# A change to a kernel

A Trainium2 kernel in raw Bass. Each change is traced through the code before it is run; then its result is given, and at the end why.

## The inputs

From the reference program:

~~~python
D_MODEL = 2048
BATCH = 1
SEQ = 512
DEPTH = 1
CONV_WIDTH = D_MODEL // 2
CONV_KERNEL = 31
N_HEADS = 8
HEAD_DIM = D_MODEL // (4 * N_HEADS)
V_DIM = 2 * HEAD_DIM
ATTN_WIDTH = N_HEADS * V_DIM
QK_WIDTH = 2 * N_HEADS * HEAD_DIM
Q_BLOCK = 128
NORM_EPS = 1e-6
SPLITS = (CONV_WIDTH, CONV_WIDTH, CONV_WIDTH, QK_WIDTH, QK_WIDTH, ATTN_WIDTH, ATTN_WIDTH, D_MODEL, D_MODEL)
IN_WIDTH = 3 * CONV_WIDTH + 2 * QK_WIDTH + 2 * ATTN_WIDTH + 2 * D_MODEL
_first_inputs = first_inputs
_narrow_inputs = first_inputs
CTX_LEN = 256
GRID_W = 64
D_MIX = D_MODEL
D_GDN = D_MIX // 2
D_RWKV = D_MIX - D_GDN
GDN_HEAD = 128
GDN_HEADS = D_GDN // GDN_HEAD
RWKV_HEAD = 64
RWKV_HEADS = D_RWKV // RWKV_HEAD
CONV_K = 5
CHUNK = 64
LORA_W = 96
LORA_A = 96
EPS = 1e-6
GN_EPS = 64e-5
GDN_COLS = 4 * D_GDN + 4 * GDN_HEADS
RWKV_SHIFT_COLS = 3 * D_RWKV + 2 * LORA_W + 2 * LORA_A
RWKV_COLS = RWKV_SHIFT_COLS + D_RWKV
IN_COLS = GDN_COLS + RWKV_COLS
_first_inputs_2 = second_inputs
def setup_inputs(seed=0):
    out = dict(first_inputs(seed))
    for name, value in second_inputs(seed + 1).items():
        if name != "x":
            out[name + "_2"] = value
    return out
def setup_inputs(seed=0):
    import zlib
    import numpy as np
    out = dict(_drawn_inputs(seed))
    spreads = {}
    factors = {'gdn_a_log_2': 2.824,
     'gdn_norm_g_2': 2.85,
     'rwkv_k_k_2': 2.701,
     'rwkv_gn_g_2': 2.968,
     'rwkv_gn_b_2': 3.024}
    for name, (base, spread) in spreads.items():
        noise = np.random.default_rng([zlib.crc32(name.encode()), seed]).standard_normal(out[name].shape)
        drawn = base * np.exp(spread * noise) if base else spread * noise
        out[name] = jnp.asarray(drawn.astype(out[name].dtype))
    for name, factor in factors.items():
        out[name] = (out[name] * factor).astype(out[name].dtype)
    return out
~~~

## The kernel

This version passes the check below. Parts that the changes do not touch are left out, as marked.

~~~python
import math
from contextlib import ExitStack
import numpy as np
import concourse.bass as bass
from concourse import mybir
F32 = mybir.dt.float32
F32R = mybir.dt.float32r
ALU = mybir.AluOpType
ACT = mybir.ActivationFunctionType
AX = mybir.AxisListType
P = 128
D = 2048
# ... lines 13 to 21 left out
CK = 31
# ... lines 23 to 28 left out
NCH = TA // C
NCC = TC // C
# ... lines 31 to 35 left out
GW = 1024
# ... lines 37 to 40 left out
SYS = NCH * (RH + GH)
BATCH = NCH * GH
class Link:
    def __init__(self, eng, sem):
        self.eng, self.sem, self.base, self.n, self.i, self.per = eng, sem, 0, 0, None, 0
    def __call__(self, ins):
        ins.then_inc(self.sem, 1)
        self.n += 1
        at = self.base + self.n
        self.eng.wait_ge(self.sem, at if self.i is None else self.i * self.per + at)
    def enter(self, i, per):
        self.base, self.n, self.i, self.per = self.base + self.n, 0, i, per
    def leave(self, times):
        assert self.n == self.per, f"the body signals {self.n} times, not {self.per}"
        self.base, self.n, self.i = self.base + times * self.per, 0, None
# ... lines 56 to 80 left out
CT = CW // P
PAD = CK - 1
TILES_HEAD = 6
# ... lines 84 to 127 left out
    link(nc.gpsimd.affine_select(out=k.ident[:], in_=k.ident[:], compare_op=ALU.not_equal, fill=1.0,
                                 base=0, pattern=[[-1, P]], channel_multiplier=1))
# ... lines 130 to 136 left out
        link(nc.gpsimd.affine_select(out=m, in_=m, compare_op=ALU.is_ge, fill=0.0, base=-strict,
                                     pattern=[[sign, C]], channel_multiplier=-sign))
# ... lines 139 to 144 left out
class Opening:
# ... lines 146 to 149 left out
    def __init__(self, nc, st, k, x, w, c, vectors, xs, hT):
# ... lines 151 to 163 left out
        names = ("c_in", "zeroed", "act_ok", "vec_in", "pick_ok", "mm", "taken", "cols", "cols_ok", "squared", "var", "root", "normed", "tr",
                 "out", "high", "low", "chain", "achain", "pchain")
# ... lines 166 to 184 left out
    def squares(self, act_e):
        link = Link(act_e, self.s["achain"])
# ... lines 187 to 209 left out
    def normalise(self, dve):
        nc, link = self.nc, Link(dve, self.s["chain"])
# ... lines 212 to 218 left out
        self.link = link
    def columns(self, dve, b):
# ... lines 221 to 224 left out
        for part in range(2):
            self.link(nc.vector.tensor_tensor(self.sc[:, part, ks], self.ps_c[:, part, ks], self.vec[:, part, ks], ALU.add))
# ... lines 227 to 245 left out
    def turn_columns(self, pe, i):
        b, part = divmod(i, 2)
        if i == 0:
            pe.wait_ge(self.s["pick_ok"], 1)
        if part == 0 and b > 0:
            pe.wait_ge(self.s["cols_ok"], b)
        pe.wait_ge(self.s["taken"], i + 1)
        for j in range(4):
            last = self.nc.tensor.matmul(self.ps_c[:, part, 4 * b + j:4 * b + j + 1], self.sums[:, i % 2, j * P:(j + 1) * P], self.pick[:],
                                         start=True, stop=True)
        last.then_inc(self.s["cols"], 1)
    def turn(self, pe, b):
        if b == 0:
            pe.wait_ge(self.k.ident_ok, 1)
        for kt in range(4 * b, 4 * b + 4):
            if b > 0:
                pe.wait_ge(self.s["out"], kt - 3)
            for t in range(TT):
                if kt == 0:
                    pe.wait_ge(self.s["normed"], t + 1)
                last = self.nc.tensor.matmul(self.ps_t[:, kt % 4, t * P:(t + 1) * P], self.xs[:, t, kt * P:(kt + 1) * P], self.k.ident[:],
                                             start=True, stop=True)
            last.then_inc(self.s["tr"], 1)
def opening(nc, k, a, proj, xs, hT):
    with Stage(nc, "open") as st:
        k.ident_ok = st.sem("ident_ok")
        m = Opening(nc, st, k, a["x"][0], a["w_ada_groups"], a["c_columns"], a["opening_vectors"], xs, hT)
        with nc.Block() as block:
# ... lines 274 to 281 left out
            def _(pool):
                m.clear(pool)
                build_constants(nc, pool, Link(pool, m.s["pchain"]), k)
            @block.tensor
            def _(pe):
                for i in range(2 * m.PAIRS):
                    for q in range(m.QUARTERS):
                        m.multiply(pe, m.QUARTERS * i + q)
                    if i % 2 == 0:
                        m.turn(pe, i // 2)
# ... lines 292 to 316 left out
class Conv:
    def __init__(self, nc, st, k, conv_w, conv_b, cn_g, cn_b, convT, room, scratch, ps):
# ... lines 319 to 324 left out
        self.sq = room
        self.cz = room
        self.mean, self.rstd = scratch
        names = ("loaded", "u_done", "gated", "sums", "mean_ok", "centred", "squared", "var", "root", "normed", "acted", "z_used", "chain")
# ... lines 329 to 335 left out
    def start(self, dve):
        self.link = Link(dve, self.s["chain"])
# ... lines 338 to 349 left out
    def taps_of(self, dve, proj, i, part):
        link, nc = self.link, self.nc
        acc, u = self.convT[:, i, :], self.up[:, i % 2]
        first, end = (1 + 5 * part if part else 0), min(CK, 6 + 5 * part)
        if part == 0:
# ... lines 355 to 357 left out
        for j in range(first, end):
# ... lines 359 to 362 left out
        if part == 5:
# ... lines 364 to 375 left out
        at = self.convT[:, 4 * half:4 * half + 4]
# ... lines 377 to 398 left out
        at = self.convT[:, 4 * half:4 * half + 4]
# ... lines 400 to 415 left out
class Attention:
    def __init__(self, nc, st, k, lams, subln_g, attnT, room):
# ... lines 418 to 425 left out
        self.sc = room[:, 0:4].rearrange("p (b m) n -> p b m n", b=2)
        self.aT = room[:, 4:8]
# ... lines 428 to 433 left out
        names = ("loaded", "dist_ok", "lam_a", "lam_v", "sc_done", "biased", "exped", "weights", "tr", "tr_out", "v_tr", "v_out",
                 "pv", "o_sq", "ms", "var", "root", "o_out", "chain", "achain", "pchain")
# ... lines 436 to 441 left out
    def distances(self, pool):
        nc, link = self.nc, Link(pool, self.s["pchain"])
# ... lines 444 to 447 left out
        link(nc.gpsimd.affine_select(out=self.dist[:], in_=self.dist[:], compare_op=ALU.is_ge, fill=-1e30, base=T - P,
                                     pattern=[[-1, 2 * T - P]], channel_multiplier=1))
        pool.sem_inc(self.s["dist_ok"], 1)
    def start_act(self, act_e):
        self.alink = Link(act_e, self.s["achain"])
# ... lines 453 to 455 left out
    def start(self, dve):
        nc, lam, lam_in = self.nc, self.lam, self.lam_in
        link = self.link = Link(dve, self.s["chain"])
# ... lines 459 to 546 left out
        nc, link, sc, stat = self.nc, self.link, self.sc, self.stat
# ... lines 548 to 558 left out
        nc, link, sc = self.nc, self.link, self.sc
# ... lines 560 to 572 left out
        nc, link = self.nc, self.link
        dve.wait_ge(self.s["root"], h + 1)
        at = self.attnT[:, h, :]
# ... lines 576 to 581 left out
class Modulator:
# ... lines 583 to 585 left out
    def __init__(self, nc, st, k, parts):
# ... lines 587 to 594 left out
        names = ("v_in", "v_ok", "v_act", "mm", "sums", "rows", "taken", "chain")
        self.s = {n: st.sem("m_" + n) for n in names}
        self.w_in, self.stored = st.sems("mw_in", 2), st.sem("mstored")
        self.blocks = [(w.rearrange("(g j p) c -> g p j c", p=P, j=self.GROUP), c, mod, rows)
                       for _, w, mod, rows, first, end in parts for c in range(first, end, self.COLS)]
# ... lines 600 to 607 left out
    def choose(self, dve):
        link = Link(dve, self.s["chain"])
# ... lines 610 to 621 left out
    def multiply(self, pe, m):
        if m == 0:
            pe.wait_ge(self.s["v_act"], 1)
        if m % 4 == 0 and m > 0:
            pe.wait_ge(self.s["rows"], m // 4)
# ... lines 627 to 639 left out
    def store(self, act_e, b):
        _, c, mod, rows = self.blocks[b]
# ... lines 642 to 644 left out
        self.nc.scalar.activation(self.row[:], self.ps[0:4, 1, :], ACT.Copy).then_inc(self.s["rows"], 1)
        act_e.wait_ge(self.s["rows"], b + 1)
        act_e.dma_start(mod[:, c:c + self.COLS], self.row[rows]).then_inc(self.stored, 16)
# ... lines 648 to 666 left out
def conv_at(n):
    i, part = divmod(n - 2, TILES_HEAD)
    return (i, part) if n >= 2 and i < CT else None
def front(nc, k, a, hT, proj, convT, attnT, p1, mod1, mod2):
    with Stage(nc, "front") as st:
        room = st.sb("room", [P, CT, T])
        proj.ps = st.ps("ps", [P, 2, BANK])
        attn = Attention(nc, st, k, (a["lam_q1"][0], a["lam_k1"][0], a["lam_q2"][0], a["lam_k2"][0]), a["subln_g"][0], attnT, room)
        conv = Conv(nc, st, k, a["conv_w"][0], a["conv_b"][0], a["cn_g"][0], a["cn_b"][0], convT, room, (attn.sq[:], attn.rstd[:]), attn.ps_m[:])
# ... lines 676 to 792 left out
class Merge:
    CT, UNITS, ROOM = CW // P, 2 * (D // P), 4
# ... lines 795 to 950 left out
class Middle:
    CT2 = TC // P
    TURN = 16
    def __init__(self, nc, st, k, w, a, mod1, mod2, x1, hT, hc, merged):
# ... lines 955 to 961 left out
        self.part = self.y[:, 2:4]
# ... lines 963 to 965 left out
        self.rows = st.sb("rows", [KT, 4, P])
# ... lines 967 to 972 left out
        names = ("gate_in", "gate_ok", "rows_in", "cols_tr", "cols_ok", "ctx_in", "c_sq", "c_var", "c_root", "c_normed", "c_tr", "c_out",
                 "c_high", "c_low", "squared", "var1", "root1", "x_in", "x1_ok", "sq2", "var2", "root2", "normed", "tr", "out", "high",
                 "low", "stored", "chain", "achain")
# ... lines 976 to 985 left out
    def load_gate(self, sp):
        first = 2 * D
        for to, row in ((self.gate[:], self.mod1[0, first:first + D]), (self.part[:, 0], self.a["b_ada"][0, first:first + D]),
                        (self.part[:, 1], self.a["g_post"][0])):
            sp.dma_start(to, row.partition_broadcast(P)).then_inc(self.s["gate_in"], 16)
    def load_rows(self, sp):
        sp.dma_start(self.vec[:], self.a["middle_vectors"]).then_inc(self.s["rows_in"], 16)
        for j in range(2):
            sp.dma_start(self.rows[:, 2 * j:2 * j + 2, :], self.mod2[j, 0:2 * D].rearrange("(s k n) -> k s n", s=2, k=KT)).then_inc(self.s["rows_in"], 16)
# ... lines 995 to 1007 left out
    def begin(self, dve):
        self.dlink = Link(dve, self.s["chain"])
    def make_gate(self, dve, part):
        if part == 0:
            dve.wait_ge(self.s["gate_in"], 48)
        self.link(self.nc.vector.tensor_tensor(self.gate[:], self.gate[:], self.part[:, part], (ALU.add, ALU.mult)[part]))
        if part == 1:
            dve.sem_inc(self.s["gate_ok"], 1)
    def turn_rows(self, pe):
        pe.wait_ge(self.s["rows_in"], 48)
        for j in range(4):
            last = self.nc.tensor.matmul(self.side[:, 0, j * KT:(j + 1) * KT], self.rows[:, j, :], self.k.ident[0:KT, 0:KT], start=True, stop=True)
# ... lines 1020 to 1029 left out
    def ctx_squares(self, act_e):
        act_e.wait_ge(self.s["ctx_in"], 16 * self.CT2)
        link = Link(act_e, self.s["achain"])
# ... lines 1033 to 1108 left out
        at = slice(t, t + 1)
# ... lines 1110 to 1112 left out
        at = slice(t, t + 1)
# ... lines 1114 to 1116 left out
        at = slice(t, t + 1)
# ... lines 1118 to 1122 left out
    def turn(self, pe):
        one = lambda kt, t: self.nc.tensor.matmul(self.turned(kt)[:, t * P:(t + 1) * P], self.x[:, t, kt * P:(kt + 1) * P], self.k.ident[:],
                                                  start=True, stop=True)
        for t in range(TT):
            pe.wait_ge(self.s["normed"], t + 1)
            for kt in range(8):
                last = one(kt, t)
                if t == TT - 1:
                    last.then_inc(self.s["tr"], 1)
        for kt in range(8, KT):
            pe.wait_ge(self.s["out"], kt - 7)
            for t in range(TT):
                last = one(kt, t)
            last.then_inc(self.s["tr"], 1)
# ... lines 1137 to 1150 left out
def middle(nc, k, a, mod1, mod2, x1, hT, hc, merged):
    with Stage(nc, "mid") as st:
# ... lines 1153 to 1155 left out
        with nc.Block() as block:
# ... lines 1157 to 1171 left out
            def _(pe):
# ... lines 1173 to 1179 left out
                m.turn(pe)
# ... lines 1181 to 1235 left out
class Closing:
    def __init__(self, nc, st, w, a, mod2, x1, out):
# ... lines 1238 to 1246 left out
        names = ("gate_in", "gain_in", "gate_ok", "z_in", "sum_ok", "squared", "weighed", "var", "root", "inv_ok", "stored", "chain")
        self.s = {n: st.sem("c_" + n) for n in names}
        self.done = st.sems("done", 2)
    def load(self, sp):
        first = 2 * D
        sp.dma_start(self.gate[:], self.mod2[0, first:first + D].partition_broadcast(P)).then_inc(self.s["gate_in"], 16)
        sp.dma_start(self.gain[:], self.a["b_ada_2"][0, first:first + D].partition_broadcast(P)).then_inc(self.s["gate_in"], 16)
# ... lines 1254 to 1287 left out
    def variance(self, dve):
        nc, link = self.nc, Link(dve, self.s["chain"])
# ... lines 1290 to 1372 left out
GATE_ROWS = 2 * 32
class Projection2:
# ... lines 1375 to 1400 left out
    def multiply(self, pe, n):
# ... lines 1402 to 1405 left out
        for h, first, end in ((self.h[0], 0, T), (self.h[1], T, TA)):
            if end > TILES2[n][3]:
                continue
            for kt in range(KT):
                for term, (x, y) in enumerate(TERMS):
                    last = self.nc.tensor.matmul(self.ps[0:width, n % 3, first:end], self.wb[:, n % 2, x, kt, 0:width],
# ... lines 1412 to 1414 left out
class DeltaGates:
    def __init__(self, nc, st, k, gT, dt_bias, a_log, room):
        self.nc, self.k, self.gT, self.sources, self.gx = nc, k, gT, (dt_bias, a_log), room
# ... lines 1418 to 1429 left out
    def start(self, dve):
        link = self.link = Link(dve, self.s["dchain"])
# ... lines 1432 to 1435 left out
    def take(self, act_e, proj):
        link = self.alink = Link(act_e, self.s["achain"])
# ... lines 1438 to 1444 left out
    def spread(self, pe, proj):
        pe.wait_ge(proj.ev, 1)
        pe.wait_ge(self.s["placed"], 1)
        for first, end in ((0, T), (T, TA)):
            last = self.nc.tensor.matmul(proj.ps[:, 0, first:end], self.place[:], self.flat[:, first:end], start=True, stop=True)
        last.then_inc(self.s["spread"], 1)
    def magnitude(self, dve, proj):
        nc, link, x, e = self.nc, self.link, self.gT[0:GATE_ROWS, :], self.gx[:, 0, :]
# ... lines 1453 to 1461 left out
    def series(self, dve, part):
        nc, link = self.nc, self.link
        x, (e, y, acc) = self.gT[0:GATE_ROWS, :], (self.gx[:, n, :] for n in range(3))
        if part == 0:
# ... lines 1466 to 1468 left out
        elif part == 1:
# ... lines 1470 to 1474 left out
        elif part == 2:
# ... lines 1476 to 1482 left out
    def add_up(self, dve, d):
        nc, link = self.nc, self.link
        RUN, RUNS = 16, C // 16
        rows = slice(32 * d, 32 * d + 32)
        v = self.gT[rows, :].rearrange("p (m n) -> p m n", n=RUN)
        at = lambda n, size: size - 1 - n if d else n
# ... lines 1489 to 1491 left out
        v = self.gT[rows, :].rearrange("p (c b n) -> p c b n", b=RUNS, n=RUN)
        before = self.gx[rows, 0, 0:NCH * RUNS].rearrange("p (c b) -> p c b", b=RUNS)
# ... lines 1494 to 1502 left out
class ShortConv:
    def __init__(self, nc, st, p2, conv_w, out):
# ... lines 1505 to 1508 left out
        self.s = {n: st.sem("cv_" + n) for n in ("loaded", "conv", "silu", "chain")}
# ... lines 1510 to 1517 left out
    def start(self, dve):
        self.link = Link(dve, self.s["chain"])
# ... lines 1520 to 1557 left out
class Shift:
    def __init__(self, nc, st, p2, mu):
# ... lines 1560 to 1563 left out
        self.s = {n: st.sem("mx_" + n) for n in ("loaded", "mixed", "chain", "tick")}
# ... lines 1565 to 1567 left out
    def start(self, pool):
        self.link = Link(pool, self.s["chain"])
# ... lines 1570 to 1585 left out
    def mix(self, pool, proj, n):
        nc, link, m, (_, col, _, w) = self.nc, self.link, MIX2.index(n), TILES2[n]
        tile, x, dx = (col - OFF_R) // P, self.x[:, m % 3], self.dx
        pool.wait_ge(proj.ev, TAKEN2[n + 1])
        for p, rows, q in self.pieces(tile):
            r = slice(p, p + rows)
            gx, gd = (y[r, 0:T].rearrange("p (a b) -> p a b", b=GRID) for y in (x, dx))
            sub = lambda to, a, b: link(nc.gpsimd.tensor_tensor(to, a, b, ALU.subtract))
            def neg(to, a):
                pool.sem_inc(self.s["tick"], 1)
# ... lines 1596 to 1616 left out
        pool.sem_inc(self.s["tick"], 1)
# ... lines 1618 to 1624 left out
class InverseNorms:
    ROWS = 2 * GH + RH
    GROUP = 4
    def __init__(self, nc, st, k, k_k, norms):
# ... lines 1629 to 1636 left out
        self.s = {n: st.sem("n_" + n) for n in ("loaded", "ready", "squared", "summed", "taken", "folded", "var", "root", "inv", "stored", "chain")}
    def load(self, sp):
        sp.dma_start(self.kk[:], self.k_k).then_inc(self.s["loaded"], 16)
    def start(self, dve):
        nc, at = self.nc, self.ROWS - 1
        link = self.link = Link(dve, self.s["chain"])
# ... lines 1643 to 1668 left out
    def add(self, pe, n):
# ... lines 1670 to 1678 left out
        for first, end, at, tiles in parts:
            for g in range(self.GROUP):
# ... lines 1681 to 1685 left out
                last = self.nc.tensor.matmul(self.ps[self.ROWS * g:self.ROWS * (g + 1), first:end], pick, self.sq[:, g, at:at + end - first],
# ... lines 1687 to 1691 left out
    def fold_groups(self, pe):
        pe.wait_ge(self.s["taken"], 1)
        for first, end in ((0, T), (T, TA)):
            last = self.nc.tensor.matmul(self.ps[0:self.ROWS, first:end], self.fold[:], self.sq[:, 0, first:end], start=True, stop=True)
# ... lines 1696 to 1727 left out
def second(nc, k, a, hT, hc, gates_scr, p2, norms, ahead):
    with Stage(nc, "in2") as st:
# ... lines 1730 to 1732 left out
        room = out[0:GATE_ROWS].rearrange("p a b -> p (a b)")[:, 0:3 * TA].rearrange("p (a b) -> p a b", b=TA)
        gates = DeltaGates(nc, st, k, gT, a["gdn_dt_bias_2"][0], a["gdn_a_log_2"][0], room)
# ... lines 1735 to 1834 left out
R_PARTS = (("home", C, R_AT + 2 * C, NCH), ("read", R_AT + 3 * C, C, T // C), ("turn", R_AT + 4 * C, 2 * C, NCH),
           ("mix", R_AT + 6 * C, 2 * C, T // C))
R_COLS = R_AT + 8 * C
class DeltaInputs:
    AT = 85120
    def __init__(self, st, p2, norms, gates_scr):
        self.p2, self.norms, self.gates_scr = p2, norms, gates_scr
        at = self.AT
# ... lines 1843 to 1847 left out
        self.g_in, self.n_in = st.sem("g_in"), st.sem("n_in")
        self.x_in, self.stored = st.sems("x_in", 3), st.sems("g_stored", 2)
    def load_common(self, sp):
        sp.dma_start(self.gT[:], self.gates_scr).then_inc(self.g_in, 16)
        sp.dma_start(self.inv[:], self.norms).then_inc(self.n_in, 16)
    def load(self, sp, i):
        for j, (x, width) in enumerate(((self.q, T), (self.k, TA), (self.v, TA))):
            rows = slice(i * P + j * GW, (i + 1) * P + j * GW)
            sp.dma_start(x[:, i % 3], self.p2[rows, 0:width]).then_inc(self.x_in[i % 3], 16)
# ... lines 1857 to 1859 left out
class DeltaPrep:
    ROWS = InverseNorms.ROWS
    def __init__(self, nc, st, k, given, g_scr, systems):
        self.nc, self.k, self.given, self.g_scr, self.systems = nc, k, given, g_scr, systems
# ... lines 1864 to 1891 left out
    def start(self, dve):
        nc, ident = self.nc, self.k.ident
        link = self.link = Link(dve, self.s["dchain"])
# ... lines 1895 to 1923 left out
    def scales(self, pe, i):
        if i == 0:
            pe.wait_ge(self.s["sel_ok"], 2)
            pe.wait_ge(self.given.n_in, 16)
# ... lines 1928 to 2006 left out
    def start_act(self, act_e):
        self.alink = Link(act_e, self.s["achain"])
# ... lines 2009 to 2026 left out
    def store(self, sp, i):
# ... lines 2028 to 2032 left out
        for d in range(2):
# ... lines 2034 to 2037 left out
            rows = self.systems[d, 0:NCH * GH, :].rearrange("(c h) (s t) -> h s c t", h=GH, t=C)
            sp.dma_start(rows[i:i + 1].rearrange("h s c t -> (h s) c t"),
                         self.nb[64 * d:64 * d + 64, u]).then_inc(self.stored[u], 16)
def delta_prep(nc, k, given, ahead, g_scr, systems):
    with Stage(nc, "gprep") as st:
        m = DeltaPrep(nc, st, k, given, g_scr, systems)
# ... lines 2044 to 2050 left out
                    if i == 4:
                        ahead.load_common(sp)
                    if i >= 5:
                        ahead.load(sp, i - 5)
            @block.tensor
            def _(pe):
                m.turn_gates(pe)
                for i in range(GH):
                    m.broadcast(pe, i, 0)
                    if i > 0:
                        m.turn_keys(pe, i - 1)
                    m.scales(pe, i)
                    m.broadcast(pe, i, 1)
                    m.products(pe, i)
                    m.turn_values(pe, i)
                m.turn_keys(pe, GH - 1)
            @block.scalar
            def _(act_e):
                m.start_act(act_e)
                for i in range(GH):
                    m.from_start(act_e, i, 0)
                    m.from_start(act_e, i, 1)
                    m.exponentials(act_e, i)
                    m.values_out(act_e, i)
            @block.vector
            def _(dve):
                m.start(dve)
                for i in range(GH):
                    m.differences(dve, i, 0)
                    if i == 0:
                        m.select(dve)
                    else:
                        m.tails(dve, i - 1)
                    m.scale_keys(dve, i)
                    m.heads(dve, i, 0)
                    m.differences(dve, i, 1)
                    m.hold(dve, i)
                    m.heads(dve, i, 1)
                    m.weights(dve, i)
                m.tails(dve, GH - 1)
HC = C // 2
BLOCK = HC * C + HC
class Solver:
    AT = 85120
# ... lines 2095 to 2100 stand in the diff
        self.rows = self.n[:, 0:C * C]
def substitute(ops, link, m, d, steps):
    y = m.n.rearrange("p (b r) -> p b r", r=BLOCK)[:, :, 0:HC * C].rearrange("p b (i j) -> p b i j", j=C)
    if steps.start == 0:
        link(ops.memset(m.rows[:, 0:C * C:C + 1], 2.0))
    for step in steps:
        j = HC - 1 - step if d else step
        a, after = (slice(j, HC), slice(0, j)) if d else (slice(0, j + 1), slice(j + 1, HC))
        na, ni = step + 1, HC - 1 - step
        t = m.tmp[:, 0:2 * na * ni].rearrange("p (b x y) -> p b x y", b=2, y=ni)
        link(ops.tensor_tensor(t, y[:, :, a, j:j + 1].to_broadcast([BATCH, 2, na, ni]),
                               y[:, :, j:j + 1, after].to_broadcast([BATCH, 2, na, ni]), ALU.mult))
        link(ops.tensor_tensor(y[:, :, a, after], y[:, :, a, after], t, ALU.subtract))
def turn(eng, ops, link, m, d):
    eng.sem_inc(m.tick, 1)
    link(ops.memset(m.rows[:, 0:C * C:C + 1], 1.0))
    full = m.rows.rearrange("p (i j) -> p i j", j=C)
    lo, hi = slice(0, HC), slice(HC, C)
    near, far = (hi, lo) if d else (lo, hi)
    flip = lambda x: x.rearrange("p i j -> p j i")
    link(ops.tensor_copy(full[:, far, near], flip(full[:, near, far])))
    link(ops.tensor_copy(full[:, near, far], flip(full[:, near, near])))
def rows_of(systems, batch, d):
    return systems[d, batch * BATCH:(batch + 1) * BATCH, :]
SPLIT = 20
def begin(nc, pool, link, m, systems, batch, d, before):
    pool.dma_start(m.rows, rows_of(systems, batch, d)).then_inc(m.n_in, 16)
    pool.wait_ge(m.n_in, before * 16 + 16)
    substitute(nc.gpsimd, link, m, d, range(0, SPLIT))
def end(nc, pool, link, m, systems, batch, d):
    substitute(nc.gpsimd, link, m, d, range(SPLIT, HC - 1))
    turn(pool, nc.gpsimd, link, m, d)
    pool.sem_inc(m.tick, 1)
    pool.dma_start(rows_of(systems, batch, d), m.rows).then_inc(m.y_out, 16)
STEPS = [(T // C + i, NCH - 1 - i, False) for i in range(NCC)] + [(i, T // C - 1 - i, True) for i in range(T // C)]
def quarter(half, d):
    r = HC * d
    own = slice(64 * half + r, 64 * half + r + HC)
    other = slice(64 * half + HC - r, 64 * half + C - r)
    return own, other, slice(HC - r, C - r), slice(r, r + HC)
class RwkvInputs:
    AT = 179424
    def __init__(self, st, p2, norms, w_up, a_up, vectors):
        self.p2, self.norms, self.ups, self.vectors = p2, norms, (w_up, a_up), vectors
        at = self.AT
# ... lines 2146 to 2152 left out
        self.r, self.k, self.v = ([y[:, first:end] for y in x] for first, end in ((0, T), (T, T + TA), (T + TA, T + 2 * TA)))
# ... lines 2154 to 2161 left out
    def load(self, sp, i):
        u = i % 3
        rows = lambda at: slice(at + i * P, at + (i + 1) * P)
        sp.dma_start(self.r[u], self.p2[rows(OFF_R), 0:T]).then_inc(self.x_in[u], 16)
        sp.dma_start(self.k[u], self.p2[rows(OFF_R + GW), :]).then_inc(self.x_in[u], 16)
        sp.dma_start(self.v[u], self.p2[rows(OFF_R + 2 * GW), :]).then_inc(self.x_in[u], 16)
        for d in range(2):
            for j, w in enumerate(self.ups):
                sp.dma_start(self.up[:, u, j, d, :], w[d][:, rows(0)]).then_inc(self.x_in[u], 16)
# ... lines 2171 to 2177 left out
class RwkvPrep:
# ... lines 2179 to 2182 left out
    def __init__(self, nc, st, k, given, r_scr, v_scr, bonus, systems):
        self.nc, self.k, self.given, self.r_scr, self.v_scr, self.bonus_out, self.systems = nc, k, given, r_scr, v_scr, bonus, systems
# ... lines 2185 to 2195 left out
        self.obs = [st.sb(f"ob{u}", [P, NCH, R_COLS], at=Solver.AT + 18688 + u * 4 * NCH * R_COLS) for u in range(3)]
# ... lines 2197 to 2199 left out
        names = ("low_ok", "sel_ok", "x_free", "norms", "keyed", "zw", "za", "w_out", "a_out",
                 "g_ok", "exped", "ops_ok", "mb", "mk", "m_out", "tokb", "tokk", "tokv", "b_out", "k_out", "v_out",
                 "bon_ps", "bon_ok", "vchain", "achain", "tick")
# ... lines 2203 to 2212 left out
    def start(self, dve):
        nc = self.nc
        link = self.link = Link(dve, self.s["vchain"])
# ... lines 2216 to 2223 left out
    def start_act(self, act_e):
        self.alink = Link(act_e, self.s["achain"])
# ... lines 2226 to 2299 left out
    def mask(self, dve, i, d, name):
# ... lines 2301 to 2303 left out
        first = self.ob(i, d)[:, :, col:col + C]
        both = bass.AP(first.tensor, first.offset, [first.ap[0], first.ap[1], [other - col, 2], first.ap[2]])
# ... lines 2306 to 2315 left out
    def products(self, pe, sem, lhs, rhs, ps, width):
        pe.sem_inc(self.s["tick"], 1)
# ... lines 2318 to 2378 left out
    def store(self, sp, i, d):
# ... lines 2380 to 2382 left out
        for h in range(2):
            rows = self.systems[d, NCH * GH:SYS, :].rearrange("(q h c) (s t) -> (q h) s c t", c=NCH, h=2, t=C)
            sp.dma_start(rows[2 * i + h:2 * i + h + 1].rearrange("q s c t -> (q s) c t"),
# ... lines 2386 to 2400 left out
def rwkv_prep(nc, k, before, given, ahead, solver, r_scr, v_scr, bonus, systems):
    with Stage(nc, "rprep") as st:
        m = RwkvPrep(nc, st, k, given, r_scr, v_scr, bonus, systems)
        with nc.Block() as block:
            @block.gpsimd
            def _(pool):
                link = solver.link = Link(pool, solver.chain)
                before.finish(pool)
                for n, (batch, d) in enumerate(((0, 0), (0, 1), (1, 0), (1, 1))):
# ... lines 2410 to 2412 left out
                    if n > 0:
                        pool.wait_ge(solver.y_out, 16 * n)
                        pool.sem_inc(solver.tick, 1)
                    begin(nc, pool, link, solver, systems, batch, d, n)
                    if n < 3:
                        end(nc, pool, link, solver, systems, batch, d)
            @block.sync
            def _(sp):
                for i in range(RP):
# ... lines 2422 to 2425 left out
                    if i == RP - 2:
# ... lines 2427 to 2429 left out
                        sp.wait_ge(solver.y_out, 32)
# ... lines 2431 to 2510 left out
class DeltaOperands:
    AT = RwkvInputs.AT
    def __init__(self, st, g_scr, systems):
        self.g_scr, self.systems = g_scr, systems
# ... lines 2515 to 2536 left out
    def load_inverse(self, sp, k):
        for d in range(2):
            mats = self.systems[d, 0:NCH * GH, :].rearrange("(c h) (s t) -> c s h t", h=GH, t=C)
            sp.dma_start(self.inv[64 * d:64 * d + 64, k % 3], mats[STEPS[k][d]]).then_inc(self.inv_in[k % 3], 16)
class DeltaScan:
    H = GH // 2
    AT = 68736
    def __init__(self, nc, st, given, slots):
# ... lines 2545 to 2549 left out
        self.mid = st.sb("gmid", [P, GH, HC], at=given.AT + 43200)
# ... lines 2551 to 2553 left out
        self.px = self.middle_bank[:, 0:GH * HC].rearrange("p (h t) -> p h t", t=HC)
# ... lines 2555 to 2657 left out
    def start(self, dve):
        self.link = Link(dve, self.vlink)
# ... lines 2660 to 2686 left out
        nc, u, H, link, state = self.nc, k % 2, self.H, self.link, self.state
# ... lines 2688 to 2698 left out
class RwkvScan:
    A_, R_, M_AK, M_RB, M_RK, B_, K_ = (("home", R_AT + C), ("read", 0), ("home", R_AT), ("mix", 0), ("mix", C), ("turn", 0), ("turn", C))
    AT = Solver.AT + 18688
    def __init__(self, nc, st, r_scr, v_scr, systems, oT, px, po):
        self.nc, self.r_scr, self.v_scr, self.systems, self.oT = nc, r_scr, v_scr, systems, oT
# ... lines 2704 to 2707 left out
        self.inv = st.sb("rinv", [P, 3, 2, RP, C], at=Solver.AT)
        self.mid = st.sb("rmid", [P, RP, HC], at=Solver.AT + 12288)
        self.y = st.sb("ry", [P, 2, RP, RD], at=Solver.AT + 13312)
# ... lines 2711 to 2720 left out
    def load(self, sp, k):
# ... lines 2722 to 2726 left out
        home, turn = self.parts["home"], self.parts["turn"]
        at = 64 * (k // 2)
# ... lines 2729 to 2731 left out
        sp.dma_start(turn[:, u, 0], self.r_scr["turn"][c[0], 0]).then_inc(even, 16)
        sp.wait_ge(odd, at + 16)
        sp.dma_start(turn[:, u, 1], self.r_scr["turn"][c[1], 1]).then_inc(odd, 16)
# ... lines 2735 to 2740 left out
        if STEPS[k][2]:
            read, mix = self.parts["read"], self.parts["mix"]
            first, second, shown = self.shown[2 * u], self.shown[2 * u + 1], 32 * ((k - NCC) // 2)
            sp.dma_start(read[:, u, 0], self.r_scr["read"][c[0], 0]).then_inc(first, 16)
            sp.wait_ge(even, at + 64)
            sp.dma_start(read[:, u, 1], self.r_scr["read"][c[1], 1]).then_inc(first, 16)
            sp.dma_start(mix[:, u, 0], self.r_scr["mix"][c[0], 0]).then_inc(second, 16)
            sp.wait_ge(first, shown + 32)
            sp.dma_start(mix[:, u, 1], self.r_scr["mix"][c[1], 1]).then_inc(second, 16)
    def load_inverse(self, sp, k):
        if k >= 3:
            sp.wait_ge(self.s["u_ok"], 2 * (k - 2))
        for d in range(2):
            mats = self.systems[d, NCH * GH:SYS, :].rearrange("(q h c) (s t) -> c h s q t", c=NCH, h=2, t=C)
# ... lines 2755 to 2777 left out
    def term(self, bank, q, h, lhs, rhs, at, first, end):
        r, to = slice(64 * at, 64 * at + 64), slice(64 * h, 64 * h + 64)
        return self.nc.tensor.matmul(bank[to, q * C:(q + 1) * C], lhs[r, q], rhs[r, q], start=first and q == 0, stop=end and q == RP - 1)
    def part(self, k, d, at):
        name, col = at
        return self.parts[name][:, k % 2, d, :, col:col + C]
    def value_keys(self, pe, k):
# ... lines 2785 to 2789 left out
        for q in range(RP):
            for d in range(2):
                for h in range(2):
                    self.term(self.work[d], q, 1 - h if d else h, self.part(k, d, self.M_AK), self.val[:, u, d], h, True, False)
    def state_keys(self, pe, k):
# ... lines 2795 to 2798 left out
        for q in range(RP):
            for d in range(2):
                for h in range(2):
                    last = self.term(self.work[d], q, 1 - h if d else h, self.part(k, d, self.A_), self.state[:, d], h, False, True)
        last.then_inc(self.s["w_ok"], 1)
    def state_outputs(self, pe, k):
# ... lines 2805 to 2808 left out
        for q in range(RP):
            for d in range(2):
                for h in range(2):
                    last = self.term(self.po[d], q, h, self.state[:, d], self.part(k, d, self.R_), h, True, False)
# ... lines 2813 to 2822 left out
    def value_outputs(self, pe, k):
        u = k % 2
        pe.wait_ge(self.s["ro_ok"], k - NCC + 1)
        for q in range(RP):
            for d in range(2):
                for h in range(2):
                    self.term(self.po[d], q, h, self.val[:, u, 2 * d], self.part(k, d, self.M_RK), 1 - h if d else h, False, False)
    def advance(self, pe, k):
# ... lines 2831 to 2833 left out
        for n, col in enumerate((self.B_, self.K_)):
            for q in range(RP):
                for d in range(2):
                    for h in range(2):
                        rhs = self.val[:, u, 2 * d] if n else self.y[:, d]
                        last = self.term(self.work[d], q, h, self.part(k, d, col), rhs, 1 - h if d else h, n == 0, n == 1)
        last.then_inc(self.s["st_ok"], 1)
    def rest_outputs(self, pe, k):
        for q in range(RP):
            for d in range(2):
                for h in range(2):
                    last = self.term(self.po[d], q, h, self.y[:, d], self.part(k, d, self.M_RB), 1 - h if d else h, False, True)
# ... lines 2846 to 2875 left out
    def start(self, dve):
        self.link = Link(dve, self.vlink)
# ... lines 2878 to 2881 left out
        nc, u, link, state = self.nc, k % 2, self.link, self.state
# ... lines 2883 to 2912 left out
        at = g.given.AT + 44224
# ... lines 2914 to 2937 left out
        nc, link, at = self.nc, self.g.link, 2 * GH - 1
# ... lines 2939 to 2945 left out
        nc, link, ident = self.nc, self.g.link, self.k.ident
# ... lines 2947 to 2990 left out
        nc, link, y = self.nc, self.g.link, self.yT[:, t]
# ... lines 2992 to 3011 left out
    def square(self, act_e, t):
        act_e.wait_ge(self.s["centred"], t + 1)
        if t < 2:
            act_e.wait_ge(self.s["summed"], self.G_TILES)
        else:
            act_e.wait_ge(self.s["r_summed"], t - 1)
        self.nc.scalar.activation(self.sq[:, t % 2], self.r.oT[:, t], ACT.Square).then_inc(self.s["r_squared"], 1)
    def add_pair(self, pe, t):
        pe.wait_ge(self.s["r_squared"], t + 1)
        at = RH - 2 - 2 * t
        self.nc.tensor.matmul(self.r.po[0][0:RH, :], self.two[:, at:at + RH], self.sq[:, t % 2],
                              start=t == 0, stop=t == self.R_TILES - 1).then_inc(self.s["r_summed"], 1)
    def r_variance(self, dve):
        dve.wait_ge(self.s["r_summed"], self.R_TILES)
        self.g.link(self.nc.vector.tensor_scalar(self.inv[1], self.r.po[0][0:RH, :], 1.0 / RD, GN_EPS, ALU.mult, ALU.add))
        dve.sem_inc(self.s["r_var"], 1)
    def r_root(self, act_e):
        act_e.wait_ge(self.s["r_var"], 1)
        self.nc.scalar.activation(self.inv[1], self.inv[1], ACT.Sqrt).then_inc(self.s["r_root"], 1)
    def r_invert(self, dve):
        dve.wait_ge(self.s["r_root"], 1)
        self.g.link(self.nc.vector.reciprocal(self.inv[1], self.inv[1]))
        dve.sem_inc(self.s["r_inv"], 1)
    def r_spread(self, pe, t):
        if t == 0:
            pe.wait_ge(self.s["r_inv"], 1)
        if t >= 2:
            pe.wait_ge(self.s["r_normed"], t - 1)
        self.nc.tensor.matmul(self.g.work[t % 2][:], self.sel[1][:, t], self.inv[1], start=True, stop=True).then_inc(self.s["r_spread"], 1)
    def r_output(self, dve, t):
        nc, link, o = self.nc, self.g.link, self.r.oT[:, t]
        if t == 0:
            dve.wait_ge(self.s["bo_in"], 16)
            dve.wait_ge(self.s["zr_in"], 16)
        dve.wait_ge(self.s["r_spread"], t + 1)
        link(nc.vector.scalar_tensor_tensor(o, o, self.vec[:, 0, t:t + 1], self.g.work[t % 2][:], ALU.mult, ALU.mult))
        dve.sem_inc(self.s["r_normed"], 1)
        link(nc.vector.scalar_tensor_tensor(o, o, self.vec[:, 1, t:t + 1], self.bo[:, t], ALU.add, ALU.add))
        link(nc.vector.tensor_tensor(o, o, self.zr[:, t], ALU.mult))
LAG = 8
def scans(nc, k, p2, gain, vectors, bonus, before, given, first, r_scr, v_scr, systems, slots, late, yT):
    with Stage(nc, "scan") as st:
        g = DeltaScan(nc, st, given, slots)
        r_px = g.middle_bank[:, GH * HC:GH * HC + RP * HC].rearrange("p (q t) -> p q t", t=HC)
# ... lines 3056 to 3061 stand in the diff
            @block.sync
            def _(sp):
                g.load(sp, 1)
                before.finish(sp)
                sp.dma_start(second.rows, rows_of(systems, 2, 0)).then_inc(second.n_in, 16)
                before.finish_small(sp)
                for n in range(NCH + LAG):
                    if in_g(n + 2):
                        g.load(sp, n + 2)
                    if in_g(n + 3):
                        g.load_inverse(sp, n + 3)
                    if in_r(n) and in_r(n + 2):
                        r.load(sp, n + 2 - LAG)
                    if in_r(n) and in_r(n + 3):
                        r.load_inverse(sp, n + 3 - LAG)
                    if n == LAG - 3:
# ... lines 3078 to 3084 stand in the diff
                    if n == 2:
                        out.load_vectors(sp)
                    if n == NCH:
                        out.load(sp, "zg")
                out.load(sp, "bonus")
                out.load(sp, "zr")
            @block.tensor
            def _(pe):
                g.middle(pe, 0)
                g.offdiagonal(pe, 0)
                for n in range(NCH + LAG):
                    if in_g(n):
                        g.keys(pe, n)
                    if in_r(n):
                        r.state_keys(pe, n - LAG)
                        if STEPS[n - LAG][2]:
                            if n == NCH:
                                pe.wait_ge(g.s["o_out"], 4 * (T // C))
                            r.state_outputs(pe, n - LAG)
                    if in_g(n + 1):
                        if in_r(n):
                            pe.wait_ge(r.s["inv_ok"], 4 * (n - LAG) + 4)
                        g.middle(pe, n + 1)
                    if in_r(n + 1):
                        r.middle(pe, n + 1 - LAG)
                    if in_g(n):
                        if STEPS[n][2]:
                            g.state_outputs(pe, n, 0)
                        g.values(pe, n)
                    if in_r(n):
                        r.values(pe, n - LAG)
                    if in_g(n + 1):
                        if in_r(n + 1):
                            pe.wait_ge(r.s["mid_ok"], n + 2 - LAG)
                        g.offdiagonal(pe, n + 1)
                    if in_r(n + 1):
                        r.offdiagonal(pe, n + 1 - LAG)
                    if in_r(n) and STEPS[n - LAG][2]:
                        r.value_outputs(pe, n - LAG)
                    if in_g(n):
                        g.advance(pe, n, 0)
                    if in_r(n):
                        r.advance(pe, n - LAG)
                    if in_g(n):
                        g.advance(pe, n, 1)
                    if in_r(n) and STEPS[n - LAG][2]:
                        r.rest_outputs(pe, n - LAG)
                    if n >= NCH:
                        out.fold(pe, n - NCH)
                    if n > NCH:
                        out.add(pe, n - NCH - 1)
                    if in_r(n + 1):
                        r.value_keys(pe, n + 1 - LAG)
                out.add(pe, GH - 1)
                for t in range(GH + 2):
                    if t < GH:
                        out.mean(pe, t)
                    if t >= 2:
                        out.add_pair(pe, t - 2)
                        out.spread(pe, t - 2)
                for t in range(GH):
                    out.r_spread(pe, t)
            @block.scalar
            def _(act_e):
                g.to_middle(act_e, 0)
                g.complete(act_e, 0)
                for n in range(NCH + LAG):
                    if in_r(n):
                        r.negate(act_e, n - LAG)
                    if in_g(n + 1):
                        if in_r(n + 1):
                            act_e.wait_ge(r.s["mid_ps"], n + 2 - LAG)
                        g.to_middle(act_e, n + 1)
                    if in_r(n + 1):
                        r.to_middle(act_e, n + 1 - LAG)
                    if in_r(n):
                        r.take_values(act_e, n - LAG)
                    if in_g(n + 1):
                        if in_r(n + 1):
                            act_e.wait_ge(r.s["off_ps"], n + 2 - LAG)
                        g.complete(act_e, n + 1)
                    if in_r(n + 1):
                        r.complete(act_e, n + 1 - LAG)
                    if n == NCC:
                        before.finish_small(act_e)
                    if in_g(n) and STEPS[n][2]:
                        g.store(act_e, n)
                    if n >= NCH:
                        out.take(act_e, n - NCH)
                out.root(act_e)
                for t in range(GH):
                    out.square(act_e, t)
                out.r_root(act_e)
# ... lines 3178 to 3192 stand in the diff
                        g.update(dve, n, 0)
                    if in_r(n):
# ... lines 3195 to 3200 stand in the diff
                        r.start(dve)
                        out.start(dve)
                    if n == NCH - 1:
                        out.select(dve)
                out.finished(dve)
                out.variance(dve)
                out.invert(dve)
                for t in range(GH + 1):
                    if t < GH:
                        out.centre(dve, t)
                    if t >= 1:
                        out.output(dve, t - 1)
                out.r_variance(dve)
                out.r_invert(dve)
                for t in range(GH):
                    out.r_output(dve, t)
            @block.gpsimd
            def _(pool):
                first.link.eng = pool
                end(nc, pool, first.link, first, systems, 1, 1)
                link = Link(pool, second.chain)
# ... lines 3222 to 3237 stand in the diff
    pass
def program(nc, a, out):
    dram = lambda name, shape: nc.dram_tensor(name, shape, F32).ap()
    mod1 = dram("mod1", (1, 3 * D))
    mod2 = dram("mod2", (2, 3 * D))
    p1 = dram("p1", (IN1, T))
    x1 = dram("x1", (T, D))
    p2 = dram("p2", (OFF_R + SHIFT + GW, TA))
    g_scr = {name: dram(f"g_{name}", shape) for name, shape in G_PARTS.items()}
    r_scr = {name: dram(f"r_{name}", (n, 2, P, RP, width)) for name, _, width, n in R_PARTS}
    v_scr = dram("v_scr", (NCH, P, RP, C))
    norms = dram("norms", (InverseNorms.ROWS, TA))
    bonus = dram("bonus", (GW, T))
    gates_scr = dram("gates_scr", (P, TA))
    merged = dram("merged", (D, T))
    systems = dram("systems", (2, SYS, C * C))
    with Stage(nc, "all") as st:
        k = Constants()
        k.ident, k.ones, k.bd64 = (st.sb(n, [P, P]) for n in ("ident", "ones", "bd64"))
        k.mask = st.sb("mask", [P, 2, 2, C])
        k.gmask = st.sb("gmask", [P, 2, C])
        pre = st
        given_g = DeltaInputs(pre, p2, norms, gates_scr)
        given_r = RwkvInputs(pre, p2, norms, a["rwkv_w_up_2"][0], a["rwkv_a_up_2"][0], a["rwkv_vectors"])
        given_s = DeltaOperands(pre, g_scr, systems)
        solver = Solver(pre, "s")
        with Stage(nc, "b") as s1:
            hT = s1.sb("hT", [P, 2, KT, T], F32R)
            with Stage(nc, "bf") as s2:
                both = s2.sb("both", [P, KT, T])
                convT, attnT = both[:, 0:CT], both[:, CT:KT]
                with Stage(nc, "p1") as s3:
                    proj = Projection(nc, s3, hT, a["w_in_tiles"])
                    opening(nc, k, a, proj, both[:].rearrange("p (t j) n -> p t (j n)", t=TT), hT)
                    front(nc, k, a, hT, proj, convT, attnT, p1, mod1, mod2)
                merge(nc, p1, convT, attnT, a["w_branch_units"], hT[:], merged)
            hc = s1.sb("hc", [P, 2, KT, TC], F32R)
            middle(nc, k, a, mod1, mod2, x1, hT, hc, merged)
            second(nc, k, a, hT, hc, gates_scr, p2, norms, given_g)
        delta_prep(nc, k, given_g, given_r, g_scr, systems)
        rwkv_prep(nc, k, given_g, given_r, given_s, solver, r_scr, v_scr, bonus, systems)
        with Stage(nc, "b2y") as s1:
            y2T = s1.sb("y2T", [P, KT, T])
            gT = y2T[:, 0:GH]
            with Stage(nc, "b2o") as s2:
                late = s2.sb("late", [P, T // C // 2, GW])
                slots = [gT[:, 2 * c:2 * c + 2, :].rearrange("p a n -> p (a n)") for c in range(T // C // 2)] + [late[:, c] for c in range(T // C // 2)]
                scans(nc, k, p2, a["gdn_norm_g_2"][0].unsqueeze(1), a["rwkv_out_vectors"], bonus, given_r, given_s, solver, r_scr, v_scr, systems, slots, late, y2T)
# ... lines 3286 to 3290 left out
def kernel(**inputs):
# ... lines 3292 to 3304 left out
    tile = lambda w, first, width, k0=0, k=KT: np.swapaxes(np.reshape(w[k0 * P:(k0 + k) * P, first:first + width], (k, P, width)), 0, 1)
# ... lines 3306 to 3309 left out
    inputs["w_ada_groups"] = np.stack([tile(ada, part * D + b * BANK, BANK, q * Opening.GROUP, Opening.GROUP)
                                       for b in range(Opening.PAIRS) for part in range(2) for q in range(Opening.QUARTERS)])
    inputs["w_branch_units"] = np.stack([tile(inputs[w][0], b * P, P, 0, CW // P) for b in range(D // P) for w in ("w_conv_out", "w_attn_out")])
    for to, w in (("w_o_parts", "w_o"), ("w_out_parts", "w_out_2")):
# ... lines 3314 to 3328 left out
~~~

## The check

Each version is built for the chip and then run in the instruction-level simulator with its race detector on. The run must end, and the outputs must be finite and agree with the reference within bounds. A version can fail by a data race, a semaphore race, a deadlock, NaN or inf, wrong values, a read of memory that it has not written, or a refusal by the build. The simulator fills memory that was never written with NaN and refuses most reads of bytes that still belong to an earlier tile.

## Change 1, to the kernel above

~~~diff
--- before.py
+++ after.py
@@ -2095,6 +2095,7 @@
     def __init__(self, st, name, room=None):
         if room is None:
             room = st.sb(f"{name}n", [BATCH, 2 * BLOCK + HC * HC // 2], at=self.AT)
+        self.room = room
         self.n, self.tmp = room[:, 0:2 * BLOCK], room[:, 2 * BLOCK:2 * BLOCK + HC * HC // 2]
         self.n_in, self.again, self.y_out, self.chain, self.tick = (
             st.sem(name + x) for x in ("n_in", "again", "y_out", "chain", "tick"))
@@ -3056,6 +3057,7 @@
         r = RwkvScan(nc, st, r_scr, v_scr, systems, yT[:, GH:2 * GH], r_px, g.po)
         out = HeadOutputs(nc, st, k, p2, gain, vectors, bonus, g, r, late, yT)
         second = Solver(st, "sp", r.ops[0:BATCH, 1])
+        third = Solver(st, "sd", first.room)
         in_g = lambda n: 0 <= n < NCH
         in_r = lambda n: LAG <= n < NCH + LAG
         with nc.Block() as block:
@@ -3078,7 +3080,7 @@
                         r.load(sp, 0)
                     if n == LAG - 2:
                         sp.wait_ge(second.y_out, 16)
-                        sp.wait_ge(first.y_out, 80)
+                        sp.wait_ge(third.y_out, 16)
                         for m in range(3):
                             r.load_inverse(sp, m)
                         r.load(sp, 1)
@@ -3178,15 +3180,27 @@
             @block.vector
             def _(dve):
                 g.start(dve)
+                link = Link(dve, third.chain)
+                def solve(n, part):
+                    if 2 <= n < LAG - 1:
+                        if n == 2 and part == 0:
+                            dve.wait_ge(third.n_in, 16)
+                        at = 6 * (n - 2) + 2 * part
+                        substitute(nc.vector, link, third, 1, range(at, at + 2 if at + 3 < HC - 1 else HC - 1))
+                        if n == LAG - 2 and part == 2:
+                            turn(dve, nc.vector, link, third, 1)
+                            dve.sem_inc(third.again, 1)
                 for n in range(NCH + LAG):
                     if in_g(n):
                         g.remainders(dve, n)
+                        solve(n, 0)
                     if in_r(n):
                         r.negate_other(dve, n - LAG)
                     if in_g(n):
                         if in_g(n + 1):
                             g.clear(dve, n + 1)
                         g.weigh(dve, n)
+                        solve(n, 1)
                     if in_r(n):
                         r.take_other(dve, n - LAG)
                     if in_g(n):
@@ -3195,6 +3209,7 @@
                         r.update(dve, n - LAG)
                     if in_g(n):
                         g.update(dve, n, 1)
+                        solve(n, 2)
                     if in_r(n):
                         r.collect(dve, n - LAG)
                     if n == 0:
@@ -3222,16 +3237,13 @@
                 pool.wait_ge(second.n_in, 16)
                 substitute(nc.gpsimd, link, second, 0, range(0, 8))
                 pool.wait_ge(first.y_out, 64)
-                pool.dma_start(first.rows, rows_of(systems, 2, 1)).then_inc(first.again, 16)
+                pool.dma_start(first.rows, rows_of(systems, 2, 1)).then_inc(third.n_in, 16)
                 substitute(nc.gpsimd, link, second, 0, range(8, HC - 1))
                 turn(pool, nc.gpsimd, link, second, 0)
                 pool.sem_inc(second.tick, 1)
                 pool.dma_start(rows_of(systems, 2, 0), second.rows).then_inc(second.y_out, 16)
-                pool.wait_ge(first.again, 16)
-                substitute(nc.gpsimd, first.link, first, 1, range(0, HC - 1))
-                turn(pool, nc.gpsimd, first.link, first, 1)
-                pool.sem_inc(first.tick, 1)
-                pool.dma_start(rows_of(systems, 2, 1), first.rows).then_inc(first.y_out, 16)
+                pool.wait_ge(third.again, 1)
+                pool.dma_start(rows_of(systems, 2, 1), third.rows).then_inc(third.y_out, 16)
                 for n in range(NCH):
                     r.clear(pool, n)
 class Constants:
~~~

### Trace

1. The hunks in order.
- `Solver.__init__`: adds `self.room = room`, a name only.
- `scans`: `third = Solver(st, "sd", first.room)`. No SBUF is allocated; it has the bytes of `first` and five new semaphores `n_in`, `again`, `y_out`, `chain`, `tick`.
- Sync queue at `n == LAG - 2`: `first.y_out` at 80 becomes `third.y_out` at 16.
- Vector block: a new `Link(dve, third.chain)` and `solve(n, part)`, which runs `substitute` and `turn` on VectorE, called at three places.
- GpSimd block: the load of `rows_of(systems, 2, 1)` increments `third.n_in`. The Pool solve and the waits inside it go, with `pool.wait_ge(first.again, 16)` and `first.tick`. The store waits on `third.again` and increments `third.y_out`.

2. Names and bytes. `third.n`, `third.tmp` and `third.rows` are the same slices of the same `room` as those of `first`. The load still writes `first.rows`, so `third.rows` is written under the same tensor before any read. `self.room` is set after the `if`, so it exists for both kinds of solver. The prefixes `"s"`, `"sp"`, `"sd"` give distinct names such as `sdn_in` and `sn_in`. The semaphore total depends on `Stage.sem`, which is left out.

3. Shapes. `systems` rows hold `C * C` values and are split at 64 partitions per direction, so C = 64, HC = 32, BLOCK = 2080. `tmp` has 512 columns. The largest `2 * na * ni` has na + ni = 32, so 2·16·16 = 512, which fits. The view `y` reads block 0 at 0..2047 and block 1 at 2080..4127, with columns below 32. The highest index is 2080 + 31·64 + 31 = 4095, inside the 4096 loaded values. `t` is written by the multiply before the subtract reads it.

4. Are all steps covered? `2 <= n < 7` gives n = 2..6, and `HC - 1` = 31.
- n=2: at = 0, 2, 4, ranges 0-1, 2-3, 4-5.
- n=4: at = 12, 14, 16, ranges up to 17.
- n=6, part 0: at = 24, 27 < 31, range(24, 26).
- n=6, part 1: at = 26, 29 < 31, range(26, 28).
- n=6, part 2: at = 28, 31 < 31 is false, range(28, 31).
Steps 0..30 run once each, in order. The memset of 2.0 runs only when `steps.start == 0`, at n=2 part 0. `turn` follows at n=6 part 2 with d = 1, as in the removed block. The calls sit under `in_g(n)`; the PE loop folds `GH` heads for n from NCH with STEPS of length `NCC + T // C` = 4 + 8 = 12 from the reference sizes, so n = 2..6 is inside.

5. Legality on VectorE. All operands are fp32 in SBUF, with at most three free dimensions after the partition one. Both inputs of every `tensor_tensor` come from one tensor `[BATCH, ...]` starting at the same partition. The Trainium skill, VectorE: DVE Perf Modes, ties the two-instruction hang and the compiler refusal to two SBUF inputs that start in different quadrants or partitions, so neither condition arises. The same page warns that a copy with partly overlapping source and destination goes wrong in two-port mode. With d = 1, near = hi and far = lo: the first copy writes rows 0-31, columns 32-63 and reads rows 32-63, columns 0-31. The second writes rows 32-63, columns 0-31 and reads rows 32-63, columns 32-63. The element sets are disjoint in both.

6. Order within VectorE. Each new instruction goes through `link`, which increments `third.chain` on completion and makes DVE wait for that count. The count starts at 0 on a new semaphore. So subtract follows multiply, the second copy follows the first copy's read, and `dve.sem_inc(third.again, 1)` follows a wait on the last copy's completion. `eng.sem_inc(m.tick, 1)` has no waiter in the printed lines. Neighbours such as `g.remainders` and `g.weigh` have their bodies left out; `solve` touches only `room`.

7. Do the Pool accesses precede the DVE accesses? Pool runs `end(... first ..., 1, 1)` with linked instructions, stores on `first.y_out`, and passes `pool.wait_ge(first.y_out, 64)`. That semaphore has three stores from `rwkv_prep` and this fourth, so 64 means all have landed. The load is then issued, and `dve.wait_ge(third.n_in, 16)` is met by that single DMA only. Pool's last use of `first.tmp` is before a linked wait, before the load, before DVE's wait. The chain is closed for both `rows` and `tmp`.

8. The store and its consumers. `pool.wait_ge(third.again, 1)` has one incrementer. The store writes the DRAM rows that the load read, and the load's completion reached Pool through `third.n_in`, DVE and `third.again`. `sp.wait_ge(third.y_out, 16)` replaces the fifth increment of `first.y_out`. Does it still imply the first four? Pool waited for 64 before the load that starts this chain, so the batch 1 store is covered for `r.load_inverse`.

9. Aliases of `room`. `rinv` sits at `Solver.AT` with 3·2·RP·64·4 = 12288 bytes for RP = 8, `rmid` at +12288, `ry` at +13312. `room` spans (4160 + 512)·4 = 18688 bytes, so all three overlap it. `r.load_inverse` follows the `third.y_out` wait. `r.clear(pool, n)` formerly followed Pool's own solve; it now follows `pool.wait_ge(third.again, 1)`, after the last DVE access. `r.middle` and `r.to_middle` start at n = 7 and need the loaded inverse. On DVE, `r.start` and `out.start` run at `n == 0` as before; the body of `r.start` after its link is left out. `r.load(sp, 0)` at n = 5 targets `RwkvScan.AT` = `Solver.AT + 18688`, just past `room`.

10. Can the new waits form a cycle? DVE at n=2 needs `third.n_in`. Pool needs `first.y_out` 64 from itself and `second.n_in`, issued by SP before its loop after `before.finish(sp)`. No DVE step past n=2 is needed for that in the printed lines.
SP at n=6 now blocks until DVE ends `g.update(dve, 6, 1)` and the solve. By then SP has issued `g.load` up to 8 and `g.load_inverse` up to 9. DVE through n=6 needs `g.keys`, `g.values`, `g.advance` of step 6 from PE, and `g.clear(dve, 7)`. PE at n=6 runs `g.middle(pe, 7)` and `g.offdiagonal(pe, 7)`, whose inputs are loaded. `in_r(n + 1)` is first true at n = 7, so no `r` step stands in front of step 6 on PE or ScalarE. `g.load_inverse(sp, 9)` reuses slot 0 of step 6, whose readers run during trips 5 and 6, independent of SP's later wait. If `g.clear` is the counterpart, it runs on DVE. No cycle appears.

11. Values. The sequence memset, multiply, subtract, memset, copy, copy is the same fp32 arithmetic on another engine.

12. Weighing. No printed line leaves an access unordered, a step uncovered or a wait unsatisfiable. The riskiest new access is DVE writing `room`, which Pool used before and `rinv`, `rmid`, `ry` use afterwards. It is closed in front by `dve.wait_ge(third.n_in, 16)` and behind by `pool.wait_ge(third.again, 1)` and `sp.wait_ge(third.y_out, 16)`. The residual risks lie in left-out bodies: a cycle through SP's wait at n=6, then a race on the aliased bytes. The forecast is a pass.

Verdict before the run: it passes the check (chance of passing: 85 in 100).

### Result

The version passed the check.

## Why change 1 passed

A near version read memory that it had not written, or went out of bounds:

~~~text
RuntimeError: Attempt to read data for sbuf tensor scan_sdn_25253 (id: 143) accessed memory that's potentially conflicting with
  - all_sn_66 (line 68, 
~~~

From that version to this one:

~~~diff
--- before.py
+++ after.py
@@ -2096,4 +2096,5 @@
         if room is None:
             room = st.sb(f"{name}n", [BATCH, 2 * BLOCK + HC * HC // 2], at=self.AT)
+        self.room = room
         self.n, self.tmp = room[:, 0:2 * BLOCK], room[:, 2 * BLOCK:2 * BLOCK + HC * HC // 2]
         self.n_in, self.again, self.y_out, self.chain, self.tick = (
@@ -3057,5 +3058,5 @@
         out = HeadOutputs(nc, st, k, p2, gain, vectors, bonus, g, r, late, yT)
         second = Solver(st, "sp", r.ops[0:BATCH, 1])
-        third = Solver(st, "sd")
+        third = Solver(st, "sd", first.room)
         in_g = lambda n: 0 <= n < NCH
         in_r = lambda n: LAG <= n < NCH + LAG
~~~

It holds because `third` works on the very tensor that the load fills. The Pool line `pool.dma_start(first.rows, rows_of(systems, 2, 1)).then_inc(third.n_in, 16)` writes through `first`, while VectorE reads through `third`. `self.room = room` and `Solver(st, "sd", first.room)` make both names slices of one tensor.

The near version called `Solver(st, "sd")`. That takes the `room is None` branch and allocates a new tensor `sdn` at `Solver.AT`, on the bytes of `first`'s tensor `sn`. The message names that pair: a read of `scan_sdn_25253` conflicting with `all_sn_66`. It names no instruction. The reader is likely the first multiply in `substitute`: the load there also wrote `first.rows`, since the diff leaves that line alone, and the memset before the multiply writes only the diagonal under the new name.

The rule is the checker's, seen in the message: most reads of bytes that still belong to an earlier tile are refused. With equal addresses and the same waits, the near version would likely read the right bytes on a chip (not run).

The ordering rests on `dve.wait_ge(third.n_in, 16)`, `pool.wait_ge(third.again, 1)` and `sp.wait_ge(third.y_out, 16)`. The aliases `rinv`, `rmid` and `ry` in the 18688 bytes of `room` are used after those waits, as far as the printed lines go. The pass settles nothing about the chip.

The trace in hindsight. Step 2 decided it: `third.rows` and `first.rows` are slices of one tensor, the point the near version broke. Steps 7 and 8 closed the ordering.

The recount agrees: BLOCK 2080, highest index 4095, steps 0..30, 18688 bytes.

Several steps rested on left-out lines. C = 64, NCH = 12 and RP = 8 were inferred (steps 3, 4, 9). Step 7's three stores from `rwkv_prep` pass over a left-out part of that loop. Steps 6, 9 and 10 relied on unseen bodies of `g.remainders`, `r.start`, `g.load_inverse` and `r.to_middle`.

The pass settles the semaphore total and, for the simulator only, the cycle through SP's wait at n=6 and the race on the aliased bytes.

To carry over. When work moves to another engine under a new object that shares SBUF bytes with an old one, check that the new name slices the same tensor the load writes, not a second allocation at the same address. Then follow the waits into and out of those bytes.
